# A change to a kernel

A Trainium2 kernel in Tile. Each change is traced through the code before it is run; then its result is given, and at the end why.

## The inputs

From the reference program:

~~~python
D_MODEL = 1024
BATCH = 1
SEQ = 512
DEPTH = 1
DEC_BATCH = 8
DEC_SEQ = 4
PAST_LEN = 4096
PAGE_SIZE = 128
PLE_DIM = 256
D_FF = 2816
EPS = 1e-6
SSD_HEADS = 16
SSD_HEADDIM = 64
SSD_DINNER = SSD_HEADS * SSD_HEADDIM
SSD_STATE = 128
SSD_GROUPS = 2
CONV_W = 4
SSD_CHUNK = 128
CONV_DIM = SSD_DINNER + 2 * SSD_GROUPS * SSD_STATE
HG_HEADS = 8
HG_DK = 128
HG_DV = 128
HG_WIDTH = HG_HEADS * HG_DV
HG_CHUNK = 16
D_MIX = SSD_DINNER + HG_WIDTH
D_IN_PROJ = SSD_DINNER + CONV_DIM + SSD_HEADS + 2 * HG_HEADS * HG_DK + 2 * HG_WIDTH
kernel_name = "hymba_ssd_hgrn2_macaron_step"
_drawn_inputs = setup_inputs
def setup_inputs(seed: int = 0) -> dict:
    key = jax.random.key(seed)
    ks = iter(jax.random.split(key, 40))
    f32 = jnp.float32
    nrm = lambda shape, s: jax.random.normal(next(ks), shape, f32) * s
    gain = lambda shape: 1.0 + nrm(shape, 0.02)
    dt0 = jnp.exp(jax.random.uniform(next(ks), (DEPTH, SSD_HEADS), f32, np.log(1e-3), np.log(1e-1)))
    return {
        "x_prompt": nrm((BATCH, SEQ, D_MODEL), 1.0),
        "x_sample": nrm((DEC_BATCH, DEC_SEQ, D_MODEL), 1.0),
        "state_conv": nrm((DEPTH, DEC_BATCH, CONV_W - 1, CONV_DIM), 1.0),
        "state_ssm": nrm((DEPTH, DEC_BATCH, SSD_HEADS, SSD_HEADDIM, SSD_STATE), 0.1),
        "state_hgrn": nrm((DEPTH, DEC_BATCH, HG_HEADS, HG_DK, HG_DV), 0.3),
        "p_prompt": nrm((DEPTH, BATCH, SEQ, PLE_DIM), 1.0),
        "p_sample": nrm((DEPTH, DEC_BATCH, DEC_SEQ, PLE_DIM), 1.0),
        "norm_ffn1": gain((DEPTH, D_MODEL)),
        "w_ffn1_up": nrm((DEPTH, D_MODEL, 2 * D_FF), D_MODEL ** -0.5),
        "w_ffn1_down": nrm((DEPTH, D_FF, D_MODEL), D_FF ** -0.5),
        "norm_mix": gain((DEPTH, D_MODEL)),
        "w_in": nrm((DEPTH, D_MODEL, D_IN_PROJ), D_MODEL ** -0.5),
        "conv_w": nrm((DEPTH, CONV_W, CONV_DIM), CONV_W ** -0.5),
        "conv_b": nrm((DEPTH, CONV_DIM), 0.02),
        "dt_bias": dt0 + jnp.log(-jnp.expm1(-dt0)),
        "a_log": jnp.log(jax.random.uniform(next(ks), (DEPTH, SSD_HEADS), f32, 1.0, 16.0)),
        "d_skip": gain((DEPTH, SSD_HEADS)),
        "ssd_norm": gain((DEPTH, SSD_DINNER)),
        "hg_lb_logits": nrm((DEPTH + 1, HG_HEADS * HG_DK), 0.1),
        "hg_norm": gain((DEPTH, HG_WIDTH)),
        "w_out": nrm((DEPTH, D_MIX, D_MODEL), D_MIX ** -0.5),
        "norm_ffn2": gain((DEPTH, D_MODEL)),
        "w_ffn2_up": nrm((DEPTH, D_MODEL, 2 * D_FF), D_MODEL ** -0.5),
        "w_ffn2_down": nrm((DEPTH, D_FF, D_MODEL), D_FF ** -0.5),
        "norm_ple": gain((DEPTH, D_MODEL)),
        "w_ple_gate": nrm((DEPTH, D_MODEL, D_MODEL), D_MODEL ** -0.5),
        "w_ple_proj": nrm((DEPTH, PLE_DIM, D_MODEL), PLE_DIM ** -0.5),
        "ple_post_norm": gain((DEPTH, D_MODEL)),
        "norm_final": gain((D_MODEL,)),
    }
def setup_inputs(seed=0):
    import zlib
    import numpy as np
    out = dict(_drawn_inputs(seed))
    spreads = {}
    factors = {'norm_ffn1': 4.821,
     'd_skip': 38.844,
     'ssd_norm': 28.65,
     'hg_norm': 46.838,
     'norm_ffn2': 8.0,
     'norm_ple': 64.0,
     'ple_post_norm': 64.0,
     'norm_final': 7.473}
    for name, (base, spread) in spreads.items():
        noise = np.random.default_rng([zlib.crc32(name.encode()), seed]).standard_normal(out[name].shape)
        drawn = base * np.exp(spread * noise) if base else spread * noise
        out[name] = __import__('jax').numpy.asarray(drawn.astype(out[name].dtype))
    for name, factor in factors.items():
        out[name] = (out[name] * factor).astype(out[name].dtype)
    return out
~~~

## The kernel

This version passes the check below. Parts that the changes do not touch are left out, as marked.

~~~python
from contextlib import ExitStack
import numpy as np
import concourse.bass as bass
import concourse.tile as tile
from concourse import mybir
from concourse._compat import with_exitstack
F32 = mybir.dt.float32
F32R = mybir.dt.float32r
AF = mybir.ActivationFunctionType
ALU = mybir.AluOpType
PSUM = bass.MemoryType.PSUM
DRAM = bass.MemoryType.DRAM
P = 128
T = 544
TP = 512
TS_ = 32
HN = 272
NB = 8
KD = 8
NFF = 22
NH = 8
EPS = 1e-6
VEC = {}
# ... lines 24 to 29 left out
NVEC = _o
CST = {}
# ... lines 32 to 36 left out
NCST = _o
@with_exitstack
def body(ctx, tc, xT, pT, hconv, hssm, hhg, vecs, csts, scanm, w1u, w1d, w_in, w_dt, w_o, w2u, w2d, w_pg, w_pp,
         y_o, conv_o, ssmp_o, hgp_o, ssms_o, hgs_o):
    nc = tc.nc
    V, A, G, PE = nc.vector, nc.scalar, nc.gpsimd, nc.tensor
    def tt(out, a, b, op, eng=None):
        (eng or V).tensor_tensor(out=out, in0=a, in1=b, op=op)
    def stt(out, a, s, b, op0, op1):
        V.scalar_tensor_tensor(out=out, in0=a, scalar=s, in1=b, op0=op0, op1=op1)
    def ts(out, a, s1, op0, s2=None, op1=None, eng=None):
        if s2 is None:
            (eng or V).tensor_scalar(out=out, in0=a, scalar1=s1, scalar2=None, op0=op0)
        else:
            (eng or V).tensor_scalar(out=out, in0=a, scalar1=s1, scalar2=s2, op0=op0, op1=op1)
    def act(out, in_, f, scale=1.0, bias=0.0):
        A.activation(out=out, in_=in_, func=f, scale=scale, bias=bias)
    def f32(t):
        return t.bitcast(F32)
    const = ctx.enter_context(tc.tile_pool(name="const", bufs=1))
    xwp = ctx.enter_context(tc.tile_pool(name="xwp", bufs=1))
    wp = ctx.enter_context(tc.tile_pool(name="wp", bufs=3))
    dram = ctx.enter_context(tc.tile_pool(name="dram", bufs=1, space=DRAM))
    cst = const.tile([P, NCST], F32, name="cst")
    vec = const.tile([P, NVEC], F32, name="vec")
    ones = const.tile([P, P], F32, name="ones")
    epsc = const.tile([P, 1], F32, name="epsc")
    nc.sync.dma_start(vec, vecs)
    G.memset(ones, 1.0)
    G.memset(epsc, EPS)
    def vc(name, i):
        o = VEC[name][0] + i
        return vec[:, o:o + 1]
    def vs(name, a=0, b=None):
        o, w = VEC[name]
        return vec[:, o + a:o + (w if b is None else b)]
    def cs(name):
        o, w = CST[name]
        return cst[:, o:o + w]
    big = ctx.enter_context(tc.tile_pool(name="big", bufs=2, space=PSUM))
    sm = ctx.enter_context(tc.tile_pool(name="sm", bufs=4, space=PSUM))
    def small():
        return sm.tile([P, 512], F32, name="ps_s", tag="s")
    def slab(src, n=KD):
        raw = wp.tile([P, 8, P], F32, name="wraw", tag="wraw")
        hi = wp.tile([P, 8, P], F32R, name="whi", tag="whi")
        lo = wp.tile([P, 8, P], F32R, name="wlo", tag="wlo")
        nc.sync.dma_start(raw[:, :n], src)
        A.copy(hi[:, :n], raw[:, :n])
        tt(lo[:, :n], raw[:, :n], f32(hi[:, :n]), ALU.subtract)
        return hi, lo
    def mm6(ps, whi, wlo, xhi, xlo, start, stop, m=P):
        seq = ((whi, xhi), (whi, xlo), (wlo, xhi))
        for n, (w, x) in enumerate(seq):
            for hf in range(2):
                PE.matmul(ps[:m, hf, :HN], w, x[:, hf * HN:(hf + 1) * HN], start=start and n == 0,
                          stop=stop and n == 2)
    def h2(t):
        return t.rearrange("p (a b) -> p a b", a=2)
    def new_xw(tag):
        return xwp.tile([P, T], F32R, name=tag, tag="xw", bufs=16)
    def split(src, scale):
        hi = new_xw("xwh")
        lo = new_xw("xwl")
        act(hi, src, AF.Copy, scale=scale)
        stt(lo, src, scale, f32(hi), ALU.mult, ALU.subtract)
        return hi, lo
    def inv_rms(out, srcs, n):
        for hf in range(2):
            sl = slice(hf * HN, (hf + 1) * HN)
            ps = small()
            for i, src in enumerate(srcs):
                PE.matmul(ps[:, :HN], ones, src[:, sl], start=i == 0, stop=i == len(srcs) - 1)
            act(out[:, sl], ps[:, :HN], AF.Sqrt, scale=1.0 / n, bias=epsc)
        V.reciprocal(out, out)
    def rms_prep(xs, nname, sqp):
        xw = []
        acc = None
        for k in range(KD):
            xw.append(split(xs[k], vc(nname, k)))
            sq = sqp.tile([P, T], F32, name="sq", tag="sq" if k else "sqa", bufs=2 if k else 1)
            act(sq, xs[k], AF.Square)
            if acc is None:
                acc = sq
            else:
                tt(acc, acc, sq, ALU.add, eng=G if k < 6 else V)
        return xw, acc
    def rms_r(acc):
        r = xwp.tile([P, T], F32, name="r", tag="r", bufs=2)
        inv_rms(r, [acc], 1024)
        return r
    def ffn(xs, nname, wu, wd, fp):
# ... lines 129 to 131 left out
        for j in range(NFF):
            pss = []
            for q in range(2):
                hi, lo = slab(wu[2 * j + q])
                ps = big.tile([P, 2, 512], F32, name="ps_up", tag="big")
# ... lines 137 to 140 left out
                t = fp.tile([P, T], F32, name="ft", tag="ft", bufs=4)
# ... lines 142 to 146 left out
            hh = fp.tile([P, T], F32R, name="hh", tag="h", bufs=44)
            hl = fp.tile([P, T], F32R, name="hl", tag="h", bufs=44)
# ... lines 149 to 151 left out
        for m in range(KD):
            ps = big.tile([P, 2, 512], F32, name="ps_dn", tag="big")
# ... lines 154 to 160 left out
    x_sp = dram.tile([KD, P, T], F32, name="x_sp")
    acs_d = dram.tile([5, 16, P], F32, name="acs_d")
    with tc.tile_pool(name="f1", bufs=1, reuse_waits="tile") as fp:
        xs = []
        for k in range(KD):
            t = fp.tile([P, T], F32, name=f"x{k}")
            nc.scalar.dma_start(t, xT[k])
            xs.append(t)
        nc.sync.dma_start(cst, csts)
        ffn(xs, "n_f1", w1u, w1d, fp)
        for k in range(KD):
            nc.scalar.dma_start(x_sp[k], xs[k])
        xw, acc = rms_prep(xs, "n_mix", fp)
        r = rms_r(acc)
    with tc.tile_pool(name="ma", bufs=28, reuse_waits="tile") as ap:
        def ring(nm, dt=F32):
            return ap.tile([P, T], dt, name=nm, tag="a")
        def proj(src):
            hi, lo = slab(src)
            ps = big.tile([P, 2, 512], F32, name="ps_in", tag="big")
            for k in range(KD):
                mm6(ps, hi[:, k], lo[:, k], xw[k][0], xw[k][1], k == 0, k == KD - 1)
            return ps
        cT = [ring(f"cT{m}") for m in range(12)]
        zs = [ring(f"zs{m}") for m in range(8)]
        with tc.tile_pool(name="ssd", bufs=1, reuse_waits="tile") as sp:
            hist = sp.tile([P, 12, 24], F32, name="hist")
            nc.scalar.dma_start(hist, hconv)
            ncv = sp.tile([P, 12, 27], F32, name="ncv")
            SO = 3 + TP
            for m in range(12):
                ps = proj(w_in[m])
                cin = sp.tile([P, SO + 7 * NB], F32, name="cin", bufs=2)
# ... lines 194 to 202 left out
                L = SO + 7 * NB - 3
                ca = sp.tile([P, SO + 7 * NB], F32, name="ca", bufs=2)
# ... lines 205 to 211 left out
            draw = sp.tile([P, KD, 16], F32, name="draw")
            dhi = sp.tile([P, KD, 16], F32R, name="dhi")
            dlo = sp.tile([P, KD, 16], F32R, name="dlo")
# ... lines 215 to 217 left out
            ps = big.tile([P, 2, 512], F32, name="ps_dt", tag="big")
            for k in range(KD):
                mm6(ps, dhi[:, k], dlo[:, k], xw[k][0], xw[k][1], k == 0, k == KD - 1, m=16)
            dtf = sp.tile([16, T], F32, name="dtf")
# ... lines 222 to 226 left out
            dx = sp.tile([P, 80], F32, name="dx")
            G.memset(dx[:, 64:80], 0.0)
            tt(dx[:, :64], pt[:, :64], vs("dtb", 0, 64), ALU.add)
            tt(dx[:TS_, 64:80], pt[:TS_, 64:80], vs("dtb", 64, 80)[:TS_], ALU.add)
            d1 = sp.tile([P, 80], F32, name="d1")
            d2 = sp.tile([P, 80], F32, name="d2")
            dq = sp.tile([P, 80], F32, name="dq")
            dt_ = sp.tile([P, 80], F32, name="dt_")
            stt(d1, dx, -1.0, dx, ALU.mult, ALU.min)
            act(d1, d1, AF.Exp)
            ts(d2, d1, 2.0, ALU.add)
            V.reciprocal(d2, d2)
            tt(d1, d1, d2, ALU.mult)
            tt(d2, d1, d1, ALU.mult)
            ts(dq, d2, 1.0 / 19, ALU.mult)
            for n in range(17, 1, -2):
                stt(dq, dq, 1.0 / n, d2, ALU.add, ALU.mult)
            stt(dq, dq, 1.0, d1, ALU.add, ALU.mult)
            ts(dq, dq, 2.0, ALU.mult)
            stt(dt_, dx, 0.0, dq, ALU.max, ALU.add)
            av = sp.tile([P, 80], F32, name="av")
            act(av, vs("alog"), AF.Exp)
            da = sp.tile([P, 80], F32, name="da")
            stt(da, av, -1.0, dt_, ALU.mult, ALU.mult)
            pa = small()
            PE.matmul(pa[:, 0:64], cs("triu"), da[:, 0:64], start=True, stop=True)
            PE.matmul(pa[:TS_, 64:80], cs("btri")[:TS_], da[:TS_, 64:80], start=True, stop=True)
            PE.matmul(pa[:, 80:144], cs("stril"), da[:, 0:64], start=True, stop=True)
            PE.matmul(pa[:TS_, 144:160], cs("bstril")[:TS_], da[:TS_, 64:80], start=True, stop=True)
            PE.matmul(pa[:, 160:224], ones, da[:, 0:64], start=True, stop=True)
            dam = sp.tile([TS_, NB, 16], F32, name="dam")
            tt(dam, da[:TS_, 64:80].unsqueeze(1).to_broadcast([TS_, NB, 16]),
               cs("bmask")[:TS_].unsqueeze(2).to_broadcast([TS_, NB, 16]), ALU.mult)
            PE.matmul(pa[:, 224:352], ones[:TS_], dam.rearrange("p a b -> p (a b)"), start=True, stop=True)
            acs = sp.tile([P, 80], F32, name="acs")
            V.tensor_copy(acs[:, :64], pa[:, :64])
            V.tensor_copy(acs[:TS_, 64:80], pa[:TS_, 64:80])
            din = sp.tile([P, 80], F32, name="din")
            act(din[:, :64], pa[:, :64], AF.Exp)
            act(din[:TS_, 64:80], pa[:TS_, 64:80], AF.Exp)
            dend = sp.tile([P, 80], F32, name="dend")
            act(dend[:, :64], pa[:, 80:144], AF.Exp)
            act(dend[:TS_, 64:80], pa[:TS_, 144:160], AF.Exp)
            cdk = sp.tile([P, 192], F32, name="cdk")
            act(cdk, pa[:, 160:352], AF.Exp)
            pr = small()
            prs = small()
            for c in range(4):
                PE.matmul(pr[:16, c * P:(c + 1) * P], da[:, 16 * c:16 * c + 16], cs("triu"), start=True, stop=True)
            PE.matmul(prs[:16, :TS_], da[:TS_, 64:80], cs("btri")[:TS_], start=True, stop=True)
            acr = sp.tile([16, T], F32, name="acr")
            V.tensor_copy(acr[:, :TP], pr[:16])
            V.tensor_copy(acr[:, TP:], prs[:16, :TS_])
            nc.sync.dma_start(acs_d[0:4].rearrange("c h t -> h c t"), acr[:, :TP].rearrange("p (c t) -> p c t", t=P))
            nc.sync.dma_start(acs_d[4][:, :TS_], acr[:, TP:])
            St = [None, None]
            def bc3(t, o, n, w, rows=P):
                return t[:rows, o:o + n].unsqueeze(2).to_broadcast([rows, n, w])
            def ssd_chunk(c, g):
                smpl = c == 4
                n = TS_ if smpl else P
                tsl = slice(c * P, c * P + n)
                co = 16 * c + 8 * g
                Bt = cT[8 + g]
                Ct = cT[10 + g]
                tri = cs("btri")[:TS_] if smpl else cs("triu")
                E = sp.tile([P, 8, P], F32, name="E", bufs=2)
                src = acs_d[c, 8 * g:8 * g + 8, :n]
                nc.sync.dma_start(E[:n, :, :n], src.partition_broadcast(n))
                for h in range(8):
                    ts(E[:n, h, :n], E[:n, h, :n], acs[:n, co + h:co + h + 1], ALU.subtract, 0.0, ALU.min)
                act(E[:n, :, :n], E[:n, :, :n], AF.Exp)
                pc = small()
                PE.matmul(pc[:n, :n], Bt[:, tsl], Ct[:, tsl], start=True, stop=True)
                cb = sp.tile([P, P], F32, name="cb", bufs=2)
                tt(cb[:n, :n], pc[:n, :n], tri, ALU.mult)
                tt(E[:n, :, :n], E[:n, :, :n], cb[:n, :n].unsqueeze(1).to_broadcast([n, 8, n]), ALU.mult)
                px = small()
                for q in range(4):
                    PE.transpose(px[:n, q * P:(q + 1) * P], cT[4 * g + q][:, tsl], cs("ident"))
                xdt = sp.tile([P, 8, 64], F32, name="xdt", bufs=2)
                xde = sp.tile([P, 8, 64], F32, name="xde", bufs=2)
                tt(xdt[:n], px[:n].rearrange("p (h q) -> p h q", q=64), bc3(dt_, co, 8, 64, n), ALU.mult)
                tt(xde[:n], xdt[:n], bc3(dend, co, 8, 64, n), ALU.mult)
                pb = small()
                PE.transpose(pb[:n, :P], Bt[:, tsl], cs("ident"))
                Bk = sp.tile([P, P], F32, name="Bk", bufs=2)
                A.copy(Bk[:n], pb[:n, :P])
                yk = sp.tile([P, 8, 64], F32, name="yk", bufs=2)
                pi = None
                if smpl:
                    Cm = sp.tile([P, NB, TS_], F32, name="Cm", bufs=2)
                    tt(Cm, Ct[:, tsl].unsqueeze(1).to_broadcast([P, NB, TS_]),
                       cs("bcol").rearrange("p (a b) -> p a b", b=TS_), ALU.mult)
                    Bm = sp.tile([TS_, NB, P], F32, name="Bm", tag="E", bufs=2)
                    tt(Bm, Bk[:n].unsqueeze(1).to_broadcast([n, NB, P]),
                       cs("bmask")[:n].unsqueeze(2).to_broadcast([n, NB, P]), ALU.mult)
                    pi = small()
                    for b in range(NB):
                        h0 = sp.tile([P, 512], F32, name="h0", bufs=2)
                        nc.sync.dma_start(h0, hssm[g, b])
                        PE.matmul(pi[:n], Cm[:, b], h0, start=b == 0, stop=b == NB - 1)
                        pu = small()
                        PE.matmul(pu, Bm[:, b], xde[:n].rearrange("p h q -> p (h q)"), start=True, stop=True)
                        hn = sp.tile([P, 8, 64], F32, name="hn", bufs=2)
                        tt(hn, h0.rearrange("p (h q) -> p h q", q=64), bc3(cdk, 64 + 16 * b + 8 * g, 8, 64), ALU.mult)
                        tt(hn, hn, pu.rearrange("p (h q) -> p h q", q=64), ALU.add)
                        nc.sync.dma_start(ssms_o[g, b], hn.rearrange("p h q -> p (h q)"))
                else:
                    pst = small()
                    PE.matmul(pst, Bk, xde.rearrange("p h q -> p (h q)"), start=True, stop=True)
                    So = St[g]
                    if So is not None:
                        pi = small()
                        PE.matmul(pi, Ct[:, tsl], So.rearrange("p h q -> p (h q)"), start=True, stop=True)
                    Sn = sp.tile([P, 8, 64], F32, name=f"S{g}", bufs=2)
                    p3 = pst.rearrange("p (h q) -> p h q", q=64)
                    if So is None:
                        V.tensor_copy(Sn, p3)
                    else:
                        tt(Sn, So, bc3(cdk, co, 8, 64), ALU.mult)
                        tt(Sn, Sn, p3, ALU.add)
                    St[g] = Sn
                    if c == 3:
                        nc.sync.dma_start(ssmp_o[g], Sn.rearrange("p h q -> p (h q)"))
                pn = small()
                for h in range(8):
                    PE.matmul(pn[:n, 64 * h:64 * h + 64], E[:n, h, :n], xdt[:n, h], start=True, stop=True)
                pn3 = pn[:n].rearrange("p (h q) -> p h q", q=64)
                if pi is None:
                    A.copy(yk[:n], pn3)
                else:
                    tt(yk[:n], pi[:n].rearrange("p (h q) -> p h q", q=64), bc3(din, co, 8, 64, n), ALU.mult)
                    tt(yk[:n], yk[:n], pn3, ALU.add)
                py = small()
                yf = yk.rearrange("p h q -> p (h q)")
                for q in range(4):
                    PE.transpose(py[:, q * P:q * P + n], yf[:n, q * P:(q + 1) * P], cs("ident")[:n, :n])
                    stt(cT[4 * g + q][:, tsl], cT[4 * g + q][:, tsl], vc("d_skip", 4 * g + q), py[:, q * P:q * P + n],
                        ALU.mult, ALU.add)
            for c in range(5):
                for g in range(2):
                    ssd_chunk(c, g)
            for m in range(8):
                ps = proj(w_in[12 + m])
                tt(h2(zs[m]), ps[:, :, :HN], h2(r), ALU.mult)
                act(zs[m], zs[m], AF.Silu)
            for g in range(2):
                sqs = []
                for q in range(4):
                    m = 4 * g + q
                    tt(cT[m], cT[m], zs[m], ALU.mult)
                    sq = sp.tile([P, T], F32, name="ysq", tag="ysq", bufs=3)
                    act(sq, cT[m], AF.Square)
                    if q:
                        tt(sqs[0], sqs[0], sq, ALU.add, eng=G if q < 3 else V)
                    else:
                        sqs.append(sq)
                rg = sp.tile([P, T], F32, name="rg", tag="ysq", bufs=3)
                inv_rms(rg, sqs, 512)
                for q in range(4):
                    tt(cT[4 * g + q], cT[4 * g + q], rg, ALU.mult)
        o_hg = []
        with tc.tile_pool(name="hg", bufs=1, reuse_waits="tile") as hp:
            lb = hp.tile([P, 8], F32, name="lb")
            omlb = hp.tile([P, 8], F32, name="omlb")
            lt = hp.tile([P, 8], F32, name="lt")
# ... lines 394 to 397 left out
            act(lt, lt, AF.Exp)
            tt(lt, lt, lb, ALU.add)
            V.reciprocal(lt, lt)
            tt(lb, lb, lt, ALU.mult)
            ts(omlb, lb, -1.0, ALU.mult, 1.0, ALU.add)
            smask = hp.tile([P, 2, T], F32, name="smask")
            nc.scalar.dma_start(smask, scanm)
            ats = []
            for i in range(2):
                at = hp.tile([P, 4, P], F32, name=f"att{i}")
                G.memset(at, 0.0)
                ats.append(at)
            for h in range(NH):
                base = 20 + 4 * h
                def ev(i, nm):
                    ps = proj(w_in[base + i])
                    t = hp.tile([P, T], F32, name=nm, bufs=2)
                    tt(h2(t), ps[:, :, :HN], h2(r), ALU.mult)
                    return t
                f = ev(1, "f")
                act(f, f, AF.Sigmoid)
                ts(f, f, omlb[:, h:h + 1], ALU.mult, lb[:, h:h + 1], ALU.add)
                lf = hp.tile([P, T], F32, name="lf", bufs=2)
                act(lf, f, AF.Ln)
                ts(f, f, -1.0, ALU.mult, 1.0, ALU.add)
                cw = hp.tile([P, T], F32, name="cw", bufs=2)
                bb = hp.tile([P, T], F32, name="bb", bufs=2)
                V.tensor_tensor_scan(cw, smask[:, 0], lf, 0.0, op0=ALU.mult, op1=ALU.add)
                V.tensor_tensor_scan(bb, smask[:, 1], lf, 0.0, op0=ALU.mult, op1=ALU.add)
                mid = hp.tile([P, 16], F32, name="mid", bufs=2)
                V.tensor_copy(mid, cw[:, 15:TP:32])
                bm = hp.tile([P, 4, 4], F32, name="bm", bufs=2)
                V.tensor_copy(bm.rearrange("p a b -> p (a b)"), bb[:, 15:TP:32])
                ends = hp.tile([P, 12], F32, name="ends", bufs=2)
# ... lines 432 to 437 left out
                e1 = hp.tile([P, T], F32, name="e1", bufs=1)
# ... lines 439 to 442 left out
                e2 = hp.tile([P, T], F32, name="e2", bufs=1)
                act(e2[:, :TP], bb[:, :TP], AF.Exp)
                tt(e2[:, :TP], e2[:, :TP], q[:, :TP], ALU.mult)
                dcs = hp.tile([P, 12], F32, name="dcs", bufs=2)
# ... lines 447 to 453 left out
                pw = hp.tile([P, 4, 9], F32, name="pw", bufs=2)
# ... lines 455 to 461 left out
                for i in range(1, 4):
                    kp = hp.tile([P, 4, (i + 1) * 32], F32, name=f"kp{i}", bufs=1)
# ... lines 464 to 480 left out
                vk = hp.tile([P, 4, P], F32, name="vk", bufs=1)
                kk = hp.tile([P, 4, P], F32, name="kk", bufs=1)
# ... lines 483 to 493 left out
                vks = hp.tile([TS_, 2, P], F32, name="vks", bufs=2)
                A.copy(vks.rearrange("p a b -> p (a b)"), pvs[:TS_, :2 * P])
                o = hp.tile([P, T], F32, name="o", bufs=1)
                po = small()
                S = None
                for c in range(4):
                    PE.matmul(po[:, c * P:(c + 1) * P], vk[:, c], at[:, c], start=True, stop=c == 0)
                    if c:
                        PE.matmul(po[:, c * P:(c + 1) * P], S, e2[:, c * P:(c + 1) * P], start=False, stop=True)
                    psS = small()
                    PE.matmul(psS[:, :P], kk[:, c], vk[:, c], start=True, stop=True)
                    Sn = hp.tile([P, P], F32, name="S", bufs=2)
# ... lines 506 to 509 left out
                    S = Sn
                nc.sync.dma_start(hgp_o[h], S)
                A.copy(o[:, :TP], po)
                s0 = hp.tile([P, NB, P], F32, name="s0", bufs=1)
# ... lines 514 to 516 left out
                ass = hp.tile([TS_, TS_], F32, name="ass", bufs=2)
# ... lines 518 to 524 left out
                vb = hp.tile([TS_, NB, P], F32, name="vb", bufs=1)
# ... lines 526 to 537 left out
                sq = hp.tile([P, T], F32, name="osq", tag="lf", bufs=2)
                act(sq, o, AF.Square)
                ro = hp.tile([P, T], F32, name="ro", tag="lf", bufs=2)
                inv_rms(ro, [sq], P)
                oh = ring(f"oh{h}")
                stt(oh, o, vc("hg_norm", h), og, ALU.mult, ALU.mult)
                tt(oh, oh, ro, ALU.mult)
                o_hg.append(oh)
        mo = []
        for k in range(8):
            mo.append(split(cT[k], vc("ssd_norm", k)))
        for k in range(8):
            hi = ring("ohh", F32R)
            lo = ring("ohl", F32R)
            A.copy(hi, o_hg[k])
            tt(lo, o_hg[k], f32(hi), ALU.subtract)
            mo.append((hi, lo))
        with tc.tile_pool(name="mx", bufs=1, reuse_waits="tile") as xp:
            for m in range(KD):
                xt = xp.tile([P, T], F32, name="xre", bufs=3)
                nc.scalar.dma_start(xt, x_sp[m])
                ps = big.tile([P, 2, 512], F32, name="ps_wo", tag="big")
                for s in range(2):
                    hi, lo = slab(w_o[m, :, 8 * s:8 * s + 8])
                    for k in range(8):
                        kk_ = 8 * s + k
                        mm6(ps, hi[:, k], lo[:, k], mo[kk_][0], mo[kk_][1], kk_ == 0, kk_ == 15)
                tt(h2(xt), ps[:, :, :HN], h2(xt), ALU.add)
                nc.scalar.dma_start(x_sp[m], xt)
    with tc.tile_pool(name="f2", bufs=1, reuse_waits="tile") as fp:
        xs = []
        for k in range(KD):
            t = fp.tile([P, T], F32, name=f"xb{k}")
# ... lines 571 to 575 left out
        for k in range(2):
            t = fp.tile([P, T], F32, name="pt", tag="ft", bufs=4)
            nc.scalar.dma_start(t, pT[k])
            hi = fp.tile([P, T], F32R, name="pth", tag="h", bufs=44)
            lo = fp.tile([P, T], F32R, name="ptl", tag="h", bufs=44)
# ... lines 581 to 585 left out
        for q in range(2):
            hi, lo = slab(w_pp[q])
            for mm in range(4):
                ps = big.tile([P, 2, 512], F32, name="ps_e", tag="big")
                for k in range(2):
                    mm6(ps, hi[:, 2 * mm + k], lo[:, 2 * mm + k], ph[k][0], ph[k][1], k == 0, k == 1)
                e = fp.tile([P, T], F32, name="e", tag="h", bufs=44)
                V.tensor_copy(h2(e), ps[:, :, :HN])
                es.append(e)
                sq = fp.tile([P, T], F32, name="esq", tag="h", bufs=44)
# ... lines 596 to 600 left out
        re = fp.tile([P, T], F32, name="re", tag="h", bufs=44)
# ... lines 602 to 604 left out
        for m in range(KD):
            hi, lo = slab(w_pg[m])
            ps = big.tile([P, 2, 512], F32, name="ps_pg", tag="big")
# ... lines 608 to 610 left out
            t = fp.tile([P, T], F32, name="gt", tag="ft", bufs=4)
# ... lines 612 to 615 left out
            sq = fp.tile([P, T], F32, name="sq", tag="sq" if m else "sqa", bufs=2 if m else 1)
# ... lines 617 to 622 left out
        for m in range(KD):
            yo = fp.tile([P, T], F32, name="yo", tag="ft", bufs=4)
            stt(yo, xs[m], vc("n_fin", m), rf, ALU.mult, ALU.mult)
            nc.sync.dma_start(y_o[m], yo)
_INS = ["xT", "pT", "hconv", "hssm", "hhg", "vecs", "csts", "scanm", "w1u", "w1d", "w_in", "w_dt", "w_o", "w2u",
        "w2d", "w_pg", "w_pp"]
_OUTS = [("y", (KD, P, T)), ("conv", (P, 12, 27)), ("ssmp", (2, P, 512)), ("hgp", (NH, P, P)),
         ("ssms", (2, NB, P, 512)), ("hgs", (NH, P, NB, P))]
def _shape_constants():
    s = np.arange(P)
    out = np.zeros((P, NCST), np.float32)
    def put(name, a):
        o, w = CST[name]
        out[:a.shape[0], o:o + w] = a
    put("ident", np.eye(P))
    put("triu", s[:, None] <= s[None, :])
    put("stril", s[:, None] > s[None, :])
    q = np.arange(TS_)
    same = (q[:, None] // 4) == (q[None, :] // 4)
    put("btri", same & (q[:, None] <= q[None, :]))
    put("bstril", same & (q[:, None] > q[None, :]))
    put("bmask", (q[:, None] // 4) == np.arange(NB)[None, :])
    put("bcol", np.broadcast_to(((q[None, :] // 4) == np.arange(NB)[:, None]).reshape(1, 256), (P, 256)))
    sc = np.ones((P, 2, T), np.float32)
    sc[:, 0, 0:TP:32] = 0
    sc[:, 1, 0:TP:P] = 0
    sc[:, :, TP::4] = 0
    return out, sc
def _tiles(w, order=None):
    k, m = w.shape
    return w.reshape(k // P, P, m // P, P).transpose(2, 1, 0, 3)
def _layout(i):
    a = {n: np.asarray(v) for n, v in i.items()}
# ... lines 656 to 662 left out
    rep = lambda v: np.broadcast_to(np.tile(np.asarray(v).reshape(16), 5)[None], (P, 80))
    parts = {"n_f1": col(a["norm_ffn1"]), "n_mix": col(a["norm_mix"]),
# ... lines 665 to 668 left out
             "dtb": rep(a["dt_bias"]), "alog": rep(a["a_log"])}
    d["vecs"] = np.concatenate([parts[n] for n in VEC], 1)
    d["csts"], d["scanm"] = _shape_constants()
    def up(w):
        t = _tiles(w)
        return np.stack([t[:NFF], t[NFF:]], 1).reshape(2 * NFF, P, KD, P)
    d["w1u"], d["w2u"] = up(a["w_ffn1_up"][0]), up(a["w_ffn2_up"][0])
    d["w1d"], d["w2d"] = _tiles(a["w_ffn1_down"][0]), _tiles(a["w_ffn2_down"][0])
    w = a["w_in"][0]
    z, xbc, dtw, q, f, v, og = np.split(w, [1024, 2560, 2576, 3600, 4624, 5648], axis=1)
    hd = np.stack([_tiles(t) for t in (q, f, v, og)], 1).reshape(32, P, KD, P)
    d["w_in"] = np.concatenate([_tiles(xbc), _tiles(z), hd], 0)
    d["w_dt"] = dtw.reshape(KD, P, 16).transpose(1, 0, 2)
    d["w_o"] = _tiles(a["w_out"][0])
    d["w_pg"] = _tiles(a["w_ple_gate"][0])
# ... lines 684 to 686 left out
def kernel(**inputs):
# ... lines 688 to 693 left out
    for name in _INS:
        arr = np.ascontiguousarray(lay[name])
        arrays[f"in_{name}"] = arr
        args.append(nc.dram_tensor(f"in_{name}", arr.shape, mybir.dt.from_np(arr.dtype), kind="ExternalInput").ap())
    for name, shape in _OUTS:
        args.append(nc.dram_tensor(f"out_{name}", shape, F32, kind="ExternalOutput").ap())
# ... lines 700 to 704 left out
    cv = g["conv"].transpose(1, 0, 2).reshape(1536, 27)
# ... lines 706 to 714 left out
~~~

## The check

Each version is built for the chip and then run in the instruction-level simulator with its race detector on. The run must end, and the outputs must be finite and agree with the reference within bounds. A version can fail by a data race, a semaphore race, a deadlock, NaN or inf, wrong values, a read of memory that it has not written, or a refusal by the build. The simulator fills memory that was never written with NaN and refuses most reads of bytes that still belong to an earlier tile. Tile gives a tile its slot at its first write; tiles of one tag take their slots in the order in which the code first writes them, while other ready work may be reordered; a deadlock over slots is found when the kernel is built.

## Change 1, to the kernel above

~~~diff
--- before.py
+++ after.py
@@ -6,6 +6,7 @@
 from concourse._compat import with_exitstack
 F32 = mybir.dt.float32
 F32R = mybir.dt.float32r
+BF16 = mybir.dt.bfloat16
 AF = mybir.ActivationFunctionType
 ALU = mybir.AluOpType
 PSUM = bass.MemoryType.PSUM
@@ -28,6 +29,7 @@
     VEC[_n] = (_o, _w)
     _o += _w
 NVEC = _o
+UNITS = [[(0, 0), (0, 1)], [(1, 0), (1, 1)], [(2, 0)], [(2, 1)], [(3, 0)], [(3, 1)], [(4, 0)], [(4, 1)]]
 CST = {}
 _o = 0
 for _n, _w in (("ident", 128), ("triu", 128), ("stril", 128), ("btri", 32), ("bstril", 32), ("bmask", 8),
@@ -36,7 +38,7 @@
     _o += _w
 NCST = _o
 @with_exitstack
-def body(ctx, tc, xT, pT, hconv, hssm, hhg, vecs, csts, scanm, w1u, w1d, w_in, w_dt, w_o, w2u, w2d, w_pg, w_pp,
+def body(ctx, tc, xT, pT, hconv, hssm, hhg, vecs, csts, w1u, w1d, w_in, w_dt, w_o, w2u, w2d, w_pg, w_pp,
          y_o, conv_o, ssmp_o, hgp_o, ssms_o, hgs_o):
     nc = tc.nc
     V, A, G, PE = nc.vector, nc.scalar, nc.gpsimd, nc.tensor
@@ -172,7 +174,7 @@
             nc.scalar.dma_start(x_sp[k], xs[k])
         xw, acc = rms_prep(xs, "n_mix", fp)
         r = rms_r(acc)
-    with tc.tile_pool(name="ma", bufs=28, reuse_waits="tile") as ap:
+    with tc.tile_pool(name="ma", bufs=20, reuse_waits="tile") as ap:
         def ring(nm, dt=F32):
             return ap.tile([P, T], dt, name=nm, tag="a")
         def proj(src):
@@ -182,8 +184,10 @@
                 mm6(ps, hi[:, k], lo[:, k], xw[k][0], xw[k][1], k == 0, k == KD - 1)
             return ps
         cT = [ring(f"cT{m}") for m in range(12)]
-        zs = [ring(f"zs{m}") for m in range(8)]
-        with tc.tile_pool(name="ssd", bufs=1, reuse_waits="tile") as sp:
+        with ExitStack() as mix:
+            dp = mix.enter_context(tc.tile_pool(name="dtp", bufs=1, reuse_waits="tile"))
+            cvs = ExitStack()
+            sp = cvs.enter_context(tc.tile_pool(name="cv", bufs=1, reuse_waits="tile"))
             hist = sp.tile([P, 12, 24], F32, name="hist")
             nc.scalar.dma_start(hist, hconv)
             ncv = sp.tile([P, 12, 27], F32, name="ncv")
@@ -231,7 +235,7 @@
             d1 = sp.tile([P, 80], F32, name="d1")
             d2 = sp.tile([P, 80], F32, name="d2")
             dq = sp.tile([P, 80], F32, name="dq")
-            dt_ = sp.tile([P, 80], F32, name="dt_")
+            dt_ = dp.tile([P, 80], F32, name="dt_")
             stt(d1, dx, -1.0, dx, ALU.mult, ALU.min)
             act(d1, d1, AF.Exp)
             ts(d2, d1, 2.0, ALU.add)
@@ -246,7 +250,7 @@
             stt(dt_, dx, 0.0, dq, ALU.max, ALU.add)
             av = sp.tile([P, 80], F32, name="av")
             act(av, vs("alog"), AF.Exp)
-            da = sp.tile([P, 80], F32, name="da")
+            da = dp.tile([P, 80], F32, name="da")
             stt(da, av, -1.0, dt_, ALU.mult, ALU.mult)
             pa = small()
             PE.matmul(pa[:, 0:64], cs("triu"), da[:, 0:64], start=True, stop=True)
@@ -258,16 +262,16 @@
             tt(dam, da[:TS_, 64:80].unsqueeze(1).to_broadcast([TS_, NB, 16]),
                cs("bmask")[:TS_].unsqueeze(2).to_broadcast([TS_, NB, 16]), ALU.mult)
             PE.matmul(pa[:, 224:352], ones[:TS_], dam.rearrange("p a b -> p (a b)"), start=True, stop=True)
-            acs = sp.tile([P, 80], F32, name="acs")
+            acs = dp.tile([P, 80], F32, name="acs")
             V.tensor_copy(acs[:, :64], pa[:, :64])
             V.tensor_copy(acs[:TS_, 64:80], pa[:TS_, 64:80])
-            din = sp.tile([P, 80], F32, name="din")
+            din = dp.tile([P, 80], F32, name="din")
             act(din[:, :64], pa[:, :64], AF.Exp)
             act(din[:TS_, 64:80], pa[:TS_, 64:80], AF.Exp)
-            dend = sp.tile([P, 80], F32, name="dend")
+            dend = dp.tile([P, 80], F32, name="dend")
             act(dend[:, :64], pa[:, 80:144], AF.Exp)
             act(dend[:TS_, 64:80], pa[:TS_, 144:160], AF.Exp)
-            cdk = sp.tile([P, 192], F32, name="cdk")
+            cdk = dp.tile([P, 192], F32, name="cdk")
             act(cdk, pa[:, 160:352], AF.Exp)
             pr = small()
             prs = small()
@@ -279,7 +283,10 @@
             V.tensor_copy(acr[:, TP:], prs[:16, :TS_])
             nc.sync.dma_start(acs_d[0:4].rearrange("c h t -> h c t"), acr[:, :TP].rearrange("p (c t) -> p c t", t=P))
             nc.sync.dma_start(acs_d[4][:, :TS_], acr[:, TP:])
-            St = [None, None]
+            cvs.close()
+            sp = mix.enter_context(tc.tile_pool(name="ssd", bufs=1, reuse_waits="tile"))
+            hp = mix.enter_context(tc.tile_pool(name="hg", bufs=1, reuse_waits="tile"))
+            St = [sp.tile([P, 8, 64], F32, name=f"S{g}") for g in range(2)]
             def bc3(t, o, n, w, rows=P):
                 return t[:rows, o:o + n].unsqueeze(2).to_broadcast([rows, n, w])
             def ssd_chunk(c, g):
@@ -290,7 +297,7 @@
                 Bt = cT[8 + g]
                 Ct = cT[10 + g]
                 tri = cs("btri")[:TS_] if smpl else cs("triu")
-                E = sp.tile([P, 8, P], F32, name="E", bufs=2)
+                E = sp.tile([P, 8, P], F32, name="E", bufs=1)
                 src = acs_d[c, 8 * g:8 * g + 8, :n]
                 nc.sync.dma_start(E[:n, :, :n], src.partition_broadcast(n))
                 for h in range(8):
@@ -298,57 +305,54 @@
                 act(E[:n, :, :n], E[:n, :, :n], AF.Exp)
                 pc = small()
                 PE.matmul(pc[:n, :n], Bt[:, tsl], Ct[:, tsl], start=True, stop=True)
-                cb = sp.tile([P, P], F32, name="cb", bufs=2)
+                cb = sp.tile([P, P], F32, name="cb", bufs=1)
                 tt(cb[:n, :n], pc[:n, :n], tri, ALU.mult)
                 tt(E[:n, :, :n], E[:n, :, :n], cb[:n, :n].unsqueeze(1).to_broadcast([n, 8, n]), ALU.mult)
                 px = small()
                 for q in range(4):
                     PE.transpose(px[:n, q * P:(q + 1) * P], cT[4 * g + q][:, tsl], cs("ident"))
-                xdt = sp.tile([P, 8, 64], F32, name="xdt", bufs=2)
-                xde = sp.tile([P, 8, 64], F32, name="xde", bufs=2)
+                xdt = sp.tile([P, 8, 64], F32, name="xdt", bufs=1)
+                xde = sp.tile([P, 8, 64], F32, name="xde", bufs=1)
                 tt(xdt[:n], px[:n].rearrange("p (h q) -> p h q", q=64), bc3(dt_, co, 8, 64, n), ALU.mult)
                 tt(xde[:n], xdt[:n], bc3(dend, co, 8, 64, n), ALU.mult)
                 pb = small()
                 PE.transpose(pb[:n, :P], Bt[:, tsl], cs("ident"))
-                Bk = sp.tile([P, P], F32, name="Bk", bufs=2)
+                Bk = sp.tile([P, P], F32, name="Bk", bufs=1)
                 A.copy(Bk[:n], pb[:n, :P])
-                yk = sp.tile([P, 8, 64], F32, name="yk", bufs=2)
+                yk = sp.tile([P, 8, 64], F32, name="yk", bufs=1)
                 pi = None
                 if smpl:
-                    Cm = sp.tile([P, NB, TS_], F32, name="Cm", bufs=2)
+                    Cm = sp.tile([P, NB, TS_], F32, name="Cm", bufs=1)
                     tt(Cm, Ct[:, tsl].unsqueeze(1).to_broadcast([P, NB, TS_]),
                        cs("bcol").rearrange("p (a b) -> p a b", b=TS_), ALU.mult)
-                    Bm = sp.tile([TS_, NB, P], F32, name="Bm", tag="E", bufs=2)
+                    Bm = sp.tile([TS_, NB, P], F32, name="Bm", tag="E", bufs=1)
                     tt(Bm, Bk[:n].unsqueeze(1).to_broadcast([n, NB, P]),
                        cs("bmask")[:n].unsqueeze(2).to_broadcast([n, NB, P]), ALU.mult)
                     pi = small()
                     for b in range(NB):
-                        h0 = sp.tile([P, 512], F32, name="h0", bufs=2)
+                        h0 = sp.tile([P, 512], F32, name="h0", bufs=3)
                         nc.sync.dma_start(h0, hssm[g, b])
                         PE.matmul(pi[:n], Cm[:, b], h0, start=b == 0, stop=b == NB - 1)
                         pu = small()
                         PE.matmul(pu, Bm[:, b], xde[:n].rearrange("p h q -> p (h q)"), start=True, stop=True)
-                        hn = sp.tile([P, 8, 64], F32, name="hn", bufs=2)
-                        tt(hn, h0.rearrange("p (h q) -> p h q", q=64), bc3(cdk, 64 + 16 * b + 8 * g, 8, 64), ALU.mult)
-                        tt(hn, hn, pu.rearrange("p (h q) -> p h q", q=64), ALU.add)
-                        nc.sync.dma_start(ssms_o[g, b], hn.rearrange("p h q -> p (h q)"))
+                        h3 = h0.rearrange("p (h q) -> p h q", q=64)
+                        tt(h3, h3, bc3(cdk, 64 + 16 * b + 8 * g, 8, 64), ALU.mult)
+                        tt(h0, h0, pu, ALU.add)
+                        nc.sync.dma_start(ssms_o[g, b], h0)
                 else:
                     pst = small()
                     PE.matmul(pst, Bk, xde.rearrange("p h q -> p (h q)"), start=True, stop=True)
-                    So = St[g]
-                    if So is not None:
+                    S_ = St[g]
+                    p3 = pst.rearrange("p (h q) -> p h q", q=64)
+                    if c == 0:
+                        V.tensor_copy(S_, p3)
+                    else:
                         pi = small()
-                        PE.matmul(pi, Ct[:, tsl], So.rearrange("p h q -> p (h q)"), start=True, stop=True)
-                    Sn = sp.tile([P, 8, 64], F32, name=f"S{g}", bufs=2)
-                    p3 = pst.rearrange("p (h q) -> p h q", q=64)
-                    if So is None:
-                        V.tensor_copy(Sn, p3)
-                    else:
-                        tt(Sn, So, bc3(cdk, co, 8, 64), ALU.mult)
-                        tt(Sn, Sn, p3, ALU.add)
-                    St[g] = Sn
+                        PE.matmul(pi, Ct[:, tsl], S_.rearrange("p h q -> p (h q)"), start=True, stop=True)
+                        tt(S_, S_, bc3(cdk, co, 8, 64), ALU.mult)
+                        tt(S_, S_, p3, ALU.add)
                     if c == 3:
-                        nc.sync.dma_start(ssmp_o[g], Sn.rearrange("p h q -> p (h q)"))
+                        nc.sync.dma_start(ssmp_o[g], S_.rearrange("p h q -> p (h q)"))
                 pn = small()
                 for h in range(8):
                     PE.matmul(pn[:n, 64 * h:64 * h + 64], E[:n, h, :n], xdt[:n, h], start=True, stop=True)
@@ -364,30 +368,7 @@
                     PE.transpose(py[:, q * P:q * P + n], yf[:n, q * P:(q + 1) * P], cs("ident")[:n, :n])
                     stt(cT[4 * g + q][:, tsl], cT[4 * g + q][:, tsl], vc("d_skip", 4 * g + q), py[:, q * P:q * P + n],
                         ALU.mult, ALU.add)
-            for c in range(5):
-                for g in range(2):
-                    ssd_chunk(c, g)
-            for m in range(8):
-                ps = proj(w_in[12 + m])
-                tt(h2(zs[m]), ps[:, :, :HN], h2(r), ALU.mult)
-                act(zs[m], zs[m], AF.Silu)
-            for g in range(2):
-                sqs = []
-                for q in range(4):
-                    m = 4 * g + q
-                    tt(cT[m], cT[m], zs[m], ALU.mult)
-                    sq = sp.tile([P, T], F32, name="ysq", tag="ysq", bufs=3)
-                    act(sq, cT[m], AF.Square)
-                    if q:
-                        tt(sqs[0], sqs[0], sq, ALU.add, eng=G if q < 3 else V)
-                    else:
-                        sqs.append(sq)
-                rg = sp.tile([P, T], F32, name="rg", tag="ysq", bufs=3)
-                inv_rms(rg, sqs, 512)
-                for q in range(4):
-                    tt(cT[4 * g + q], cT[4 * g + q], rg, ALU.mult)
-        o_hg = []
-        with tc.tile_pool(name="hg", bufs=1, reuse_waits="tile") as hp:
+            o_hg = []
             lb = hp.tile([P, 8], F32, name="lb")
             omlb = hp.tile([P, 8], F32, name="omlb")
             lt = hp.tile([P, 8], F32, name="lt")
@@ -400,8 +381,11 @@
             V.reciprocal(lt, lt)
             tt(lb, lb, lt, ALU.mult)
             ts(omlb, lb, -1.0, ALU.mult, 1.0, ALU.add)
-            smask = hp.tile([P, 2, T], F32, name="smask")
-            nc.scalar.dma_start(smask, scanm)
+            smask = hp.tile([P, 2, T], BF16, name="smask")
+            G.memset(smask, 1.0)
+            G.memset(smask[:, 0, 0:TP:32], 0.0)
+            G.memset(smask[:, 1, 0:TP:P], 0.0)
+            G.memset(smask[:, :, TP::4], 0.0)
             ats = []
             for i in range(2):
                 at = hp.tile([P, 4, P], F32, name=f"att{i}")
@@ -411,7 +395,7 @@
                 base = 20 + 4 * h
                 def ev(i, nm):
                     ps = proj(w_in[base + i])
-                    t = hp.tile([P, T], F32, name=nm, bufs=2)
+                    t = hp.tile([P, T], F32, name=nm, tag=nm, bufs=2)
                     tt(h2(t), ps[:, :, :HN], h2(r), ALU.mult)
                     return t
                 f = ev(1, "f")
@@ -493,7 +477,7 @@
                 PE.transpose(pvs[:TS_, P:2 * P], bb[:, TP:], cs("ident"))
                 vks = hp.tile([TS_, 2, P], F32, name="vks", bufs=2)
                 A.copy(vks.rearrange("p a b -> p (a b)"), pvs[:TS_, :2 * P])
-                o = hp.tile([P, T], F32, name="o", bufs=1)
+                o = hp.tile([P, T], F32, name="o", tag="q", bufs=2)
                 po = small()
                 S = None
                 for c in range(4):
@@ -543,22 +527,43 @@
                 stt(oh, o, vc("hg_norm", h), og, ALU.mult, ALU.mult)
                 tt(oh, oh, ro, ALU.mult)
                 o_hg.append(oh)
-        mo = []
-        for k in range(8):
-            mo.append(split(cT[k], vc("ssd_norm", k)))
-        for k in range(8):
-            hi = ring("ohh", F32R)
-            lo = ring("ohl", F32R)
-            A.copy(hi, o_hg[k])
-            tt(lo, o_hg[k], f32(hi), ALU.subtract)
-            mo.append((hi, lo))
+                for c, g in UNITS[h]:
+                    ssd_chunk(c, g)
         with tc.tile_pool(name="mx", bufs=1, reuse_waits="tile") as xp:
+            mo = []
+            for k in range(8):
+                hi = xp.tile([P, T], F32R, name="ohh", tag="ohl", bufs=16)
+                lo = xp.tile([P, T], F32R, name="ohl", tag="ohl", bufs=16)
+                A.copy(hi, o_hg[k])
+                tt(lo, o_hg[k], f32(hi), ALU.subtract)
+                mo.append((hi, lo))
+            for g in range(2):
+                sqs = []
+                for q in range(4):
+                    m = 4 * g + q
+                    ps = proj(w_in[12 + m])
+                    z = xp.tile([P, T], F32, name="z", bufs=2)
+                    tt(h2(z), ps[:, :, :HN], h2(r), ALU.mult)
+                    act(z, z, AF.Silu)
+                    tt(cT[m], cT[m], z, ALU.mult)
+                    sq = xp.tile([P, T], F32, name="ysq", tag="ysq", bufs=3)
+                    act(sq, cT[m], AF.Square)
+                    if q:
+                        tt(sqs[0], sqs[0], sq, ALU.add, eng=G if q < 3 else V)
+                    else:
+                        sqs.append(sq)
+                rg = xp.tile([P, T], F32, name="rg", bufs=2)
+                inv_rms(rg, sqs, 512)
+                for q in range(4):
+                    m = 4 * g + q
+                    tt(cT[m], cT[m], rg, ALU.mult)
+                    mo.append(split(cT[m], vc("ssd_norm", m)))
             for m in range(KD):
                 xt = xp.tile([P, T], F32, name="xre", bufs=3)
                 nc.scalar.dma_start(xt, x_sp[m])
                 ps = big.tile([P, 2, 512], F32, name="ps_wo", tag="big")
                 for s in range(2):
-                    hi, lo = slab(w_o[m, :, 8 * s:8 * s + 8])
+                    hi, lo = slab(w_o[m, :, 8 - 8 * s:16 - 8 * s])
                     for k in range(8):
                         kk_ = 8 * s + k
                         mm6(ps, hi[:, k], lo[:, k], mo[kk_][0], mo[kk_][1], kk_ == 0, kk_ == 15)
@@ -624,7 +629,7 @@
             yo = fp.tile([P, T], F32, name="yo", tag="ft", bufs=4)
             stt(yo, xs[m], vc("n_fin", m), rf, ALU.mult, ALU.mult)
             nc.sync.dma_start(y_o[m], yo)
-_INS = ["xT", "pT", "hconv", "hssm", "hhg", "vecs", "csts", "scanm", "w1u", "w1d", "w_in", "w_dt", "w_o", "w2u",
+_INS = ["xT", "pT", "hconv", "hssm", "hhg", "vecs", "csts", "w1u", "w1d", "w_in", "w_dt", "w_o", "w2u",
         "w2d", "w_pg", "w_pp"]
 _OUTS = [("y", (KD, P, T)), ("conv", (P, 12, 27)), ("ssmp", (2, P, 512)), ("hgp", (NH, P, P)),
          ("ssms", (2, NB, P, 512)), ("hgs", (NH, P, NB, P))]
@@ -643,11 +648,7 @@
     put("bstril", same & (q[:, None] > q[None, :]))
     put("bmask", (q[:, None] // 4) == np.arange(NB)[None, :])
     put("bcol", np.broadcast_to(((q[None, :] // 4) == np.arange(NB)[:, None]).reshape(1, 256), (P, 256)))
-    sc = np.ones((P, 2, T), np.float32)
-    sc[:, 0, 0:TP:32] = 0
-    sc[:, 1, 0:TP:P] = 0
-    sc[:, :, TP::4] = 0
-    return out, sc
+    return out
 def _tiles(w, order=None):
     k, m = w.shape
     return w.reshape(k // P, P, m // P, P).transpose(2, 1, 0, 3)
@@ -668,7 +669,7 @@
              "n_ple": col(a["norm_ple"]), "ple_post": col(a["ple_post_norm"]), "n_fin": col(a["norm_final"]),
              "dtb": rep(a["dt_bias"]), "alog": rep(a["a_log"])}
     d["vecs"] = np.concatenate([parts[n] for n in VEC], 1)
-    d["csts"], d["scanm"] = _shape_constants()
+    d["csts"] = _shape_constants()
     def up(w):
         t = _tiles(w)
         return np.stack([t[:NFF], t[NFF:]], 1).reshape(2 * NFF, P, KD, P)
~~~

### Trace

1. The diff, hunk by hunk.
- `BF16`, `UNITS`: a dtype and a schedule of ten (c, g) units over eight heads.
- `body` signature, `_INS`, `_shape_constants`, `_layout`: the input `scanm` is removed.
- Pool `ma`: 28 slots become 20; the `zs` tiles go.
- Pools: `ssd` splits into `dtp` (`dt_`, `da`, `acs`, `din`, `dend`, `cdk`), a short-lived `cv`, then `ssd` and `hg` open together.
- `St`: two fixed tiles updated in place.
- `ssd_chunk`: `E`, `cb`, `xdt`, `xde`, `Bk`, `yk`, `Cm` and `Bm` (tag `E`) drop to bufs=1; `h0` rises to 3; `hn` goes, updated in `h0`.
- The SSD chunk loop and z gating move; chunks run after each head.
- `smask`: BF16, filled by memsets. `ev` gains `tag=nm`; `o` joins tag `q`, bufs=2.
- `mx`: holds the `ohh`/`ohl` tiles (16), `z`, `ysq`, `rg`; splits of `cT` follow each group.
- `w_o` slices are swapped.

2. Does `UNITS` cover every chunk in order? h=0 gives (0,0),(0,1); h=1 gives (1,0),(1,1); h=2 and h=3 give c=2; h=4 and h=5 give c=3; h=6 and h=7 give c=4. All ten units appear, c ascending for each g. Closed.

3. Who writes `smask`? `G.memset(smask, 1.0)` covers every byte, then three memsets zero steps 0:512:32 of row 0, 0:512:128 of row 1 and 512::4 of both. These are the removed `sc` values, and 0 and 1 are exact in bf16. GpSimd may write SBUF. VectorE computes in FP32 internally by the Trainium skill page "VectorE: DVE Perf Modes", and the scan's outputs `cw`, `bb` remain F32. The removed DMA has no remaining reader, since `scanm` leaves `_INS` and the signature together.

4. Are names from pool `cv` read after `cvs.close()`? `ssd_chunk` reads `dt_`, `dend`, `acs`, `din`, `cdk`, all now from `dp`. `acr` is last read by the two DMAs into `acs_d`, written above the close. `sp` inside `ssd_chunk` is looked up at call time and names the new pool. Nothing stale is reached in the printed lines.

5. `St` in place: at c=0, `V.tensor_copy(S_, p3)` fills all 512 columns of S. At c=1, `PE.matmul(pi, Ct[:, tsl], S_...)` reads before `tt(S_, S_, ...)` writes; Tile tracks that write-after-read dependency. At c=3 the DMA reads the final S. At c=4 the sample branch leaves `St` alone. The tags follow `name` (as with `att{i}`, two live tiles in a bufs=1 pool), so S0 and S1 have separate slots.

6. `ma` with 20 slots: 12 `cT` plus 8 `oh` make exactly 20, and the `ohh`/`ohl` tiles moved to `xp`, where 8 pairs fill 16 slots. Closed.

7. `split(cT[m])` for g=0 asks for `xw` slots while all 16 hold the mixer input still read by `proj(w_in[16..19])` of g=1, later in the code. Is that a cycle? Those projections need `wp` slabs, `big`, `z` (released by `tt(cT[m], cT[m], z, ...)`) and `cT[4..7]`; the g=1 norm needs `ysq` and `sm`. None reads a g=0 split, and no tag forces one of those first writes behind a split's. The splits merely wait until the g=1 projections finish; other ready work may go ahead. No cycle here.

8. `mo` order is now eight HGRN pairs, then eight SSD pairs. For s=0 the slice is 8:16, the HGRN rows of `w_out`; for s=1 it is 0:8, the SSD rows. `kk_` 0..7 and 8..15 match.

9. `h0` in place: `PE.matmul(pi[:n], Cm[:, b], h0, ...)` reads the old state before `tt(h3, h3, ...)` overwrites it, and the tracked dependency keeps that order. With three slots, b=3 needs b=0's `h0`, released after its output DMA. That alone makes no cycle.

10. Tag `E` now has a single slot: `E = sp.tile([P, 8, P], F32, name="E", bufs=1)` and `Bm = sp.tile([TS_, NB, P], F32, name="Bm", tag="E", bufs=1)`. For c=0..3 no `Bm` is written, so each `E` takes the slot after the preceding chunk's last `E[:n, h, :n]` read. Those six heads run through.

11. First sample unit, h=6, (4,0), run by hand. `E` gets the slot by `nc.sync.dma_start(E[:n, :, :n], ...)`. `E` is then read by VectorE and ScalarE, and finally by `PE.matmul(pn[:n, 64 * h:64 * h + 64], E[:n, h, :n], xdt[:n, h], ...)`, eight times, below the b loop. Its release depends on those eight matmuls. Between them stands `tt(Bm, ...)`, the first write of `Bm`, which needs the same single slot and so waits for the `pn` matmuls.

12. Can the `pn` matmuls run ahead of `Bm`? Their operands `E` and `xdt` are ready without it. Their output is not free, however: `pn = small()` is a tile of tag `s`, and tiles of one tag are first written in code order. In (4,0) that order is pc, px, pb, pi, pu(b=0) to pu(b=7), pn, py. The first write of pu(b=0) is `PE.matmul(pu, Bm[:, b], xde...)`, which reads `Bm`. So pn cannot get its bank before pu(0) through pu(7) are first written.

13. The cycle is therefore: `Bm` waits for the release of `E`; that release waits for the `pn` matmuls; `pn` waits behind pu(0) in tag `s`; pu(0) waits for `Bm`. With the old bufs=2, `Bm` took the slot the previous chunk's `E` had vacated, and the chain did not close. Reordering other ready work breaks none of the four links, so the cycle holds on every schedule.

14. Do other bufs=1 tiles add an earlier cycle? `cb`, `xdt`, `xde`, `Bk`, `yk`, `Cm` are each written once per chunk and last read inside it, with no second tile on the tag. `o` under tag `q` has two slots, for q(h) and o(h); q(h+1) waits on q(h)'s readers in head h. These close.

15. Space: `hg` and `ssd` are now open together, beside `xwp`, `wp` and `ma`. Several `hg` tiles lie in left-out lines, so the total cannot be formed; a refusal for space remains possible but unshown.

16. Weighing: the masks, the moved pools, the in-place states and the `w_o` swap all hold on the printed lines. The certain fault is the single slot of tag `E` shared by the live `E` and `Bm`, closed into a ring by tag `s`. The forecast is a slot deadlock, found while the kernel is built, at the first sample chunk.

Verdict before the run: it deadlocks (chance of passing: 4 in 100).

### Result

The version deadlocked.

~~~text
DeadlockException: Deadlock detected!
Tile Cm_8807 (needed by I-8808, InstTensorTensor from kernel.py::46) is waiting for a slot of tag 'Cm' (without tag= or offset=, a tile's tag is its name) of pool 'ssd' (bufs=1); all of that tag's slots are held by Cm_8300.
Tile h0_8329 (needed by I-8330, InstDMACopy from kernel.py::334) is waiting for a slot of tag 'h0' (without tag= or offset=, a tile's tag is its name) of pool 'ssd' (bufs=3); all of that tag's slots are held by h0_8305, h0_8313, h0_8321.
Tile Bm_8302 (needed by I-8303, InstTensorTensor from kernel.py::46) is waiting for a slot of tag 'E' of pool 'ssd' (bufs=1); all of that tag's slots are held by E_8270.
Tile ps_in_9063 (needed by I-9064, InstMatmult from kernel.py::94) is waiting for a slot of tag 'big' of pool 'big' (bufs=2); all of that tag's slots are held by ps_in_8940, ps_in_9001.
Tile whi_9271 (needed by I-9274, InstTensorCopy from kernel.py::87) is waiting for a slot of tag 'whi' (without tag= or offset=, a tile's tag is its name) of pool 'wp' (bufs=3); all of that tag's slots are held by whi_9058, whi_9120, whi_9210.
Tile wraw_9487 (needed by I-9490, InstDMACopy from kernel.py::86) is waiting for a slot of tag 'wraw' (without tag= or offset=, a tile's tag is its name) of pool 'wp' (bufs=3); all of that tag's slots are held by wraw_9270, wraw_9332, wraw_9394.
If the tiles on a line above must be live at the same time, raise bufs= for their tag or give some of them another tag.
  line 701, in kernel: with _tile.TileContext(nc) as tc:
~~~

## Trying a fix

Steps 10 to 13 found this: `Bm_8302` waits for tag `E` of pool `ssd` (bufs=1), held by `E_8270`. `Bm` can take its 4 KiB outside tag `E`; tag `vb` of pool `hg` has its exact shape and costs no further space.

~~~diff
--- before.py
+++ after.py
@@ -326,5 +326,5 @@
                     tt(Cm, Ct[:, tsl].unsqueeze(1).to_broadcast([P, NB, TS_]),
                        cs("bcol").rearrange("p (a b) -> p a b", b=TS_), ALU.mult)
-                    Bm = sp.tile([TS_, NB, P], F32, name="Bm", tag="E", bufs=1)
+                    Bm = hp.tile([TS_, NB, P], F32, name="Bm", tag="vb", bufs=1)
                     tt(Bm, Bk[:n].unsqueeze(1).to_broadcast([n, NB, P]),
                        cs("bmask")[:n].unsqueeze(2).to_broadcast([n, NB, P]), ALU.mult)
~~~

`Bm` now follows `vb` of the same head, whose readers, likely all in left-out lines of that head, come before the chunk. `vb` of head 7 then waits only for the `pu` matmuls of (4, 0), so every wait points backwards in the code. No pool grows. What remains is a fault that the deadlock hid, such as the `xw` slots in `mx` or a value or race in the moved code. A pass is likely. Chance of passing: 85 in 100.

The patched version passed the check.

The run passed, not on a chip: it confirms that `Bm` in tag `vb` cures the fault, for the check. That `vb`'s readers lie in left-out lines was a guess. "every wait points backwards in the code" is false: by step 7 the g=0 splits wait for g=1 projections placed later. Given up is some overlap: head 7's `vb` waits for (4, 0). `bufs=2` on tag `E` is another place, its space untested.

## Why change 1 failed

The rule stated under the check decides it: tiles of one tag are first written in code order, so `pn` comes after every `pu` of tag `s`. The messages do not name `pn` or tag `s`; that link comes from the code and this rule. In the passing kernel `bufs=2` on tag `E` gave `Bm` its own slot.

On a chip. The build stops while the instructions are being ordered, so no program exists and nothing reaches a chip.

The trace in hindsight. The forecast was right, and steps 10 to 13 decided it. One detail of step 14 is false: where `pi` is set, `yk` is written twice in a chunk, by the two `tt(yk[:n], ...)` calls. It is still one tile per chunk, so that step's conclusion stands.

Recounted: ten units over eight heads; 12 `cT` plus 8 `oh` make 20; 8 pairs make 16 slots; four tiles, `pc`, `px`, `pb` and `pi`, precede the first `pu`.

Step 14's words on `q` rest partly on a left-out line. Step 15 left space open: the patched version keeps the pools' sizes and builds, so that doubt is settled. So is step 7's question about `split` and `proj`, since that code is unchanged in the patched version.

To carry over. When the slots of a tag are cut, take each tile that now needs a slot still held by an earlier tile, and check whether the earlier tile's last reader must come after the later tile's first write, including through the first-write order of another tag such as the PSUM one.
